# A change to a kernel

A Trainium2 kernel in raw Bass. Each change is traced through the code before it is run; then its result is given, and at the end why.

## The inputs

From the reference program:

~~~python
D_MODEL = 1024
BATCH = 1
SEQ = 1024
DEPTH = 1
CHUNK = 64
RNN_WIDTH = 1024
RNN_HEADS = 8
RNN_HEAD_DIM = RNN_WIDTH // RNN_HEADS
CONV_WIDTH = 4
LRU_C = 8.0
SGU_WIDTH = 1024
SGU_GROUPS = 8
SGU_GROUP_DIM = SGU_WIDTH // SGU_GROUPS
SGU_BLOCK = 2 * CHUNK
D_FF = 3 * D_MODEL
FFN_CONV_WIDTH = 3
N_BRANCHES = 2
N_MOD = 6
EPS = 1e-6
IN_COLS = 2 * RNN_WIDTH + 2 * SGU_WIDTH + N_BRANCHES * D_MODEL
kernel_name = "hybrid_rglru_sgu_convffn_block"
_drawn_inputs = setup_inputs
def setup_inputs(seed: int = 0) -> dict:
    key = jax.random.key(seed)
    ks = jax.random.split(key, 26)
    def nrm(k, shape, scale):
        return jax.random.normal(k, shape, jnp.float32) * scale
    a_c = jax.random.uniform(ks[12], (DEPTH, RNN_WIDTH), jnp.float32, 0.9, 0.999)
    s = a_c ** (1.0 / LRU_C)
    lru_lambda = jnp.log(s) - jnp.log1p(-s)
    return {
        "x": nrm(ks[0], (BATCH, SEQ, D_MODEL), 1.0),
        "c": nrm(ks[1], (BATCH, D_MODEL), 1.0),
        "w_ada": nrm(ks[2], (DEPTH, D_MODEL, N_MOD * D_MODEL), D_MODEL ** -0.5),
        "b_ada": nrm(ks[3], (DEPTH, N_MOD * D_MODEL), 0.02),
        "norm_mix_g": 1.0 + nrm(ks[4], (DEPTH, D_MODEL), 0.05),
        "w_in": nrm(ks[5], (DEPTH, D_MODEL, IN_COLS), D_MODEL ** -0.5),
        "rnn_conv_w": nrm(ks[6], (DEPTH, CONV_WIDTH, RNN_WIDTH), CONV_WIDTH ** -0.5),
        "rnn_conv_b": nrm(ks[7], (DEPTH, RNN_WIDTH), 0.02),
        "lru_w_a": nrm(ks[8], (DEPTH, RNN_HEADS, RNN_HEAD_DIM, RNN_HEAD_DIM), RNN_HEAD_DIM ** -0.5),
        "lru_b_a": nrm(ks[9], (DEPTH, RNN_WIDTH), 0.02),
        "lru_w_x": nrm(ks[10], (DEPTH, RNN_HEADS, RNN_HEAD_DIM, RNN_HEAD_DIM), RNN_HEAD_DIM ** -0.5),
        "lru_b_x": nrm(ks[11], (DEPTH, RNN_WIDTH), 0.02),
        "lru_lambda": lru_lambda,
        "sgu_ln_g": 1.0 + nrm(ks[13], (DEPTH, SGU_WIDTH), 0.05),
        "sgu_ln_b": nrm(ks[14], (DEPTH, SGU_WIDTH), 0.02),
        "sgu_w_s": nrm(ks[15], (DEPTH, SGU_GROUPS, SGU_BLOCK, SGU_BLOCK), SGU_BLOCK ** -0.5),
        "sgu_b_s": 1.0 + nrm(ks[16], (DEPTH, SGU_GROUPS, SGU_BLOCK), 0.1),
        "w_branch_a": nrm(ks[17], (DEPTH, RNN_WIDTH, D_MODEL), RNN_WIDTH ** -0.5),
        "w_branch_b": nrm(ks[18], (DEPTH, SGU_WIDTH, D_MODEL), SGU_WIDTH ** -0.5),
        "w_out": nrm(ks[19], (DEPTH, D_MODEL, D_MODEL), D_MODEL ** -0.5),
        "norm_ffn_g": 1.0 + nrm(ks[20], (DEPTH, D_MODEL), 0.05),
        "w_up": nrm(ks[21], (DEPTH, D_MODEL, 2 * D_FF), D_MODEL ** -0.5),
        "ffn_conv_w": nrm(ks[22], (DEPTH, FFN_CONV_WIDTH, 2 * D_FF), FFN_CONV_WIDTH ** -0.5),
        "ffn_conv_b": nrm(ks[23], (DEPTH, 2 * D_FF), 0.02),
        "w_down": nrm(ks[24], (DEPTH, D_FF, D_MODEL), D_FF ** -0.5),
        "norm_final_g": 1.0 + nrm(ks[25], (D_MODEL,), 0.05),
    }
def setup_inputs(seed=0):
    import zlib
    import numpy as np
    out = dict(_drawn_inputs(seed))
    spreads = {}
    factors = {'lru_b_a': 38.301,
     'lru_b_x': 8.0,
     'sgu_ln_g': 6.996,
     'sgu_ln_b': 28.588,
     'ffn_conv_b': 6.072,
     'rnn_conv_b': 3.577,
     'sgu_b_s': 3.564,
     'norm_ffn_g': 2.725}
    for name, (base, spread) in spreads.items():
        noise = np.random.default_rng([zlib.crc32(name.encode()), seed]).standard_normal(out[name].shape)
        drawn = base * np.exp(spread * noise) if base else spread * noise
        out[name] = __import__('jax').numpy.asarray(drawn.astype(out[name].dtype))
    for name, factor in factors.items():
        out[name] = (out[name] * factor).astype(out[name].dtype)
    return out
~~~

## The kernel

This version passes the check below. Parts that the changes do not touch are left out, as marked.

~~~python
from contextlib import ExitStack
import concourse.bass as bass
from concourse import mybir
F32 = mybir.dt.float32
F32R = mybir.dt.float32r
ALU = mybir.AluOpType
ACT = mybir.ActivationFunctionType
AX = mybir.AxisListType.X
P = 128
HALF = 512
EPS = 1e-6
LRU_C = 8.0
def build(nc, a, out):
    _, S, D = a["x"].shape
    KT = D // P
# ... lines 16 to 54 left out
    with ExitStack() as ctx:
# ... lines 56 to 71 left out
        QUAD = 8 * HALF * 4
        KH = KT // 2
# ... lines 74 to 94 left out
        ada_w = [place(f"ada_w{i}", [KT, HALF], F32, r, o * QUAD) for i, (r, o) in enumerate(
# ... lines 96 to 103 left out
        part_acc = [place(f"part_acc{i}", [HALF], F32, r, o + i % 2 * 4 * HALF) for i, (r, o) in enumerate(
# ... lines 105 to 113 left out
        vv = place("vv", [KT, S], F32, "X")
        tg = [place(f"tg{i}", [S], F32, "T", (1 + i) * TILE) for i in range(2)]
        ws_raw = place("ws_raw", [G, P], F32, "T", 1 * TILE)
        sbias = place("sbias", [G, P], F32, "H", 3 * QUAD + TILE)
        vhat = place("vhat", [G, P], F32, "H", 3 * QUAD + 2 * TILE)
        wsT = place("wsT", [G, P], F32, "H", 3 * QUAD + 3 * TILE)
        YA_AT = {"b11": ("H", 3), "b22": ("Y", 0), "t1": ("H", 0), "t2": ("H", 1), "t3": ("H", 2), "b21": ("Y", 2), "t4": ("Y", 1)}
        ya_quad = {part: quad(f"ya_{part}", r, o * QUAD) for part, (r, o) in YA_AT.items()}
        ya_raw = {part: place(f"ya_raw_{part}", [KH, HALF], F32, r, o * QUAD + QUAD // 2) for part, (r, o) in YA_AT.items()}
        ya_pair = [place("ya_pair0", [2, S], F32, "T", TILE), place("ya_pair1", [3, S], F32, "H", 3 * QUAD)[:, 0:3:2, :]]
        ma = place("ma", [KH, S], F32, "Y", 3 * QUAD)
        yb_split = [place(f"yb_split{k}", [2, S], F32R, "H", ((3 + k // 2) % 4) * QUAD + k % 2 * 2 * TILE) for k in range(KT)]
        merged_split = place("merged_split", [KT, 2, S], F32R, "MH")
        xT = place("xT", [KT, S], F32, "X")
        mt = place("mt", [S], F32, "T", 3 * TILE)
        to1q, to2q, to3q, to4q = (quad(f"to{i + 1}q", "MY", at * QUAD) for i, at in enumerate((3, 0, 1, 2)))
        to2_last = place("to2_last", [HALF], F32, "T", 3 * TILE)
        snap_o1, snap_o5 = (place(n, [HALF], F32, "T", TILE + i * 4 * HALF) for i, n in enumerate(("snap_o1", "snap_o5")))
        sq_o = place("sq_o", [S], F32, "T", 2 * TILE)
        ada_ring = [place(f"ada_ring{i}", [D], F32, "Y", QUAD + at * TILE) for i, at in enumerate((0, 1, 3))]
        ada_acc = place("ada_acc", [D], F32, "Y", QUAD + 2 * TILE)
        QC = 2 * P
        quarter_ring = [place(f"quarter_ring{i}", [QC], F32, "H", 3 * QUAD + i * 4 * QC) for i in range(4)]
        quarter_acc = place("quarter_acc", [QC], F32, "BD", 2 * KB)
        n22, n12 = (place(n, [KH, HALF], F32, "MH", (i + 1) * QUAD) for i, n in enumerate(("n22", "n12")))
        HID_AT = [("MH", 3 * QUAD), ("MH", 3 * QUAD + QUAD // 2), ("T", TILE), ("MH", 0)]
        hid = [place(f"hid{i}", [2, S], F32R, r, o) for i, (r, o) in enumerate(HID_AT)]
        hidw = [place(f"hidw{i}", [2, S], F32, r, o) for i, (r, o) in enumerate(HID_AT)]
        part_b = [place(f"part_b{i}", [2, HALF], F32R, r, o) for i, (r, o) in enumerate(HID_AT)]
        part_t = [place(f"part_t{i}", [2, HALF], F32R, r, o) for i, (r, o) in enumerate(HID_AT)]
        raw_t = [place(f"raw_t{i}", [2, HALF], F32, r, o) for i, (r, o) in enumerate(HID_AT)]
        part_3 = [place(f"part_3{i}", [2, HALF], F32R, r, o + TILE) for i, (r, o) in enumerate(HID_AT)]
        DK = 2
        D_SIZE = 2 * DK * HALF * 4
        D_AT = [("MY", 0), ("MY", 1), ("MH", 1), ("MH", 2), ("MH", 3), ("MY", 4), ("MY", 5),
                ("MH", 4), ("MH", 5), ("MY", 2), ("MY", 3), ("MY", 6), ("MY", 7), ("MH", 6)]
        D_FREED = (1, 1, 2, 3, 3, 4, 4, 5, 5, 6, 6, 7, 7)
        dq = [place(f"dq{i}", [2, DK, HALF], F32, r, o * D_SIZE) for i, (r, o) in enumerate(D_AT)]
        q = place("q", [S], F32, "T", 3 * TILE)
        sq = place("sq", [S], F32, "MY", 3 * QUAD)
        diag = place("diag", [NB, P], F32, "MY", 3 * QUAD + TILE)
        n11_rows, n21 = place("n11_rows", [KH, S], F32, "MH", 3 * QUAD), place("n21", [KH, HALF], F32, "T", TILE)
        n11 = n11_rows[:, :, 0:HALF]
        qf = place("qf", [S], F32, "MH", QUAD)
        sqf = [place(f"sqf{i}", [HALF], F32, "MH", QUAD + TILE + i * 4 * HALF) for i in range(4)]
        fin = place("fin", [KT, S], F32, "MY")
        otok = place("otok", [NB, D], F32, "MY", 8 * TILE)
        coff = [0]
        def const(name, shape, dt=F32):
            n = 4
            for d in shape:
                n *= d
            t = place(name, shape, dt, "C", coff[0])
            coff[0] += (n + 31) // 32 * 32
            return t
        pc = const("pc", [4 * P])
        ident = const("ident", [P])
        ones = const("ones", [P])
        mod = const("mod", [6 * KT])
        s1 = const("s1", [KT])
        s2 = const("s2", [KT])
        g1h = const("g1h", [KT])
        cact = const("cact", [KT])
        hba = const("hba", [KT])
        hbx = const("hbx", [KT])
        la4 = const("la4", [KT])
        la4n = const("la4n", [KT])
        lt = const("lt", [6, KT])
        rs = const("rs", [KT])
        stats = const("stats", [2, 6])
        mv = const("mv", [2])
        sd = const("sd", [1])
        ss = const("ss", [KT])
        eps_t = const("eps_t", [1])
        rsd = const("rsd", [1])
        dsh1 = const("dsh1", [KH])
        dsh = const("dsh", [KH])
        assert coff[0] <= 4 * KB + 512, coff[0]
        def C(name, i=0, n=1):
            c0 = col[name] + i
# ... lines 194 to 200 stand in the diff
            return t[:, :, :].rearrange("p h t -> p (h t)")
        def blocks(t):
            return t[:, :, :].rearrange("p h (b t) -> p (h b) t", t=P)
        consts_made, eps_made, param_T, param_col = sem("consts_made"), sem("eps_made"), sem("param_T"), sem("param_col")
        x_landed = [sem(f"x_landed{i}") for i in range(4)]
        rows_landed = [sem(f"rows_landed{i}") for i in range(2)]
        ada_landed = [[sem(f"ada_landed{p}_{i}") for i in range(2)] for p in range(4)]
        xT_psum, xT_copied = sem("xT_psum"), [sem("xT_copied_act"), sem("xT_copied_dve")]
        x_squared, x_root, x_diag, x_rbc = sem("x_squared"), sem("x_root"), sem("x_diag"), sem("x_rbc")
        vch, silu_t, cact_ready, lam_e, lru_consts = (sem(x) for x in ("vector_step", "silu_t", "cact_ready", "lam_e", "lru_consts"))
        rbc_kept, acc_ready, row_sum, row_ready, cols_ready, s1_ready, shift_ready = (
            sem(x) for x in ("rbc_kept", "acc_ready", "row_sum", "row_ready", "cols_ready", "s1_ready", "shift_ready"))
        tn_ready, norm_hi, norm_lo, spilled = sem("tn_ready"), sem("norm_hi"), sem("norm_lo"), sem("spilled")
        u_made, sum_hi, sum_lo = sem("u_made"), sem("sum_hi"), sem("sum_lo")
        f_hi, f_lo, used = sem("f_hi"), sem("f_lo"), sem("used")
        raw_land = [sem(f"raw_land{i}") for i in range(6)]
        s_made, snapped, joined = sem("s_made"), sem("snapped"), sem("joined")
        bd_landed, bd_hi, bd_lo, bd_done = (sem(x) for x in ("bd_landed", "bd_hi", "bd_lo", "bd_done"))
        tap0, conv_done, xc_hi, xc_lo = (sem(x) for x in ("tap0", "conv_done", "xc_hi", "xc_lo"))
        gelu_done, gates_read, ach, th_ready, w1_ready = (sem(x) for x in ("gelu_done", "gates_read", "scalar_step", "th_ready", "w1_ready"))
        m2_ready, msq_ready, tail_step, scanned, y_ready = (sem(x) for x in ("m2_ready", "msq_ready", "tail_step", "scanned", "y_ready"))
        ya_spilled = [sem(f"ya_spilled{i}") for i in range(2)]
        tg_ready, tg_spilled, tg_back = sem("tg_ready"), [sem(f"tg_spilled{i}") for i in range(2)], [sem(f"tg_back{i}") for i in range(2)]
        zv_ready, ws_landed, ws_masked, ws_psum, ws_ready = (sem(x) for x in ("zv_ready", "ws_landed", "ws_masked", "ws_psum", "ws_ready"))
        r_psum, sbias_ready = sem("r_psum"), sem("sbias_ready")
        v_psum, var_ready, sd_ready, vhat_ready, mix_psum, mixed_ready, zu_ready, yb_ready = (
            sem(x) for x in ("v_psum", "var_ready", "sd_ready", "vhat_ready", "mix_psum", "mixed_ready",
                             "zu_ready", "yb_ready"))
        kept_back, ya_hi, ya_lo = [sem(f"kept_back{i}") for i in range(2)], sem("ya_hi"), sem("ya_lo")
        yb_hi, yb_lo, ma_done, mb_done, mg_hi, mg_lo = (
            sem(x) for x in ("yb_hi", "yb_lo", "ma_done", "mb_done", "mg_hi", "mg_lo"))
        ring_landed, ring_used = [sem(f"ring_landed{s}") for s in range(4)], sem("ring_used")
        ada_sum, ada_psum, mod_ready = (
            sem(x) for x in ("ada_sum", "ada_psum", "mod_ready"))
        x2_ready, sq2_ready, q2_added = (sem(x) for x in ("x2_ready", "sq2_ready", "q2_added"))
        x2_half, sq2_half, q2_half = sem("x2_half"), sem("sq2_half"), sem("q2_half")
        half_done = sem("half_done")
        ss_ready, ss_root, diag_ready, rbc_ready, nt_ready = (
            sem(x) for x in ("ss_ready", "ss_root", "diag_ready", "rbc_ready", "nt_ready"))
        dsh_ready, t_made = sem("dsh_ready"), sem("t_made")
        tap0ab, taps_done = sem("tap0ab"), sem("taps_done")
        ga_ready, g_ready, hid_hi, hid_lo = (sem(x) for x in ("ga_ready", "g_ready", "hid_hi", "hid_lo"))
        part_raw, part_hi, part_lo = sem("part_raw"), sem("part_hi"), sem("part_lo")
        part_out = [sem(f"part_{n}_out") for n in ("b", "t", "3")]
        block_landed = [sem(f"block_landed{i}") for i in range(7)]
        tile_done, down_used, fin_ready, sqf_ready, qf_added = (
            sem(x) for x in ("tile_done", "down_used", "fin_ready", "sqf_ready", "qf_added"))
        o_psum, o_act, o_dve, stored = (sem(x) for x in ("o_psum", "o_act", "o_dve", "stored"))
        H = [slice(h * HALF, (h + 1) * HALF) for h in range(2)]
        HB = NB // 2
        SEQ = [("G", 0), ("G", 1)] + [("R", m) for m in range(KT)] + [("ZV", i) for i in range(4)]
        SEQ += [("G", g) for g in range(2, KT)] + [(kind, i) for kind in ("ZU", "A", "B", "O") for i in range(4)]
        NF = len(SEQ)
        IN_HI, IN_LO = 2 + 2 * KH, 4
        YA_SUMS = 4 * KH
        O_SUMS, O_PARTS = 2 * YA_SUMS, 8
        O_ORDER = ("t1", "t2", "t1_last", "t2_last", "t3", "t3_last", "t4", "t4_last")
        O_HIGH = ("t1", "t2", "t1_last", "t3", "t2_last", "t3_last", "t4", "t4_last")
        SEQ += [("U", u) for u in range(FT)]
        NP = FT // 2 - 2
        CHUNKS = [(c, c + DK) for c in range(0, NP, DK)]
        SEQ += [("M", 0)] + [("D", (KT // 2) * c + i) for c in range(len(CHUNKS)) for i in range(KT // 2)] + [("L", 0)]
        PLAIN = 2
        LATE = (PLAIN + 1, PLAIN + 3)
        ND = KT + KT * len(CHUNKS)
        assert CHUNKS[-1][1] == NP
        AT = {item: pos for pos, item in enumerate(SEQ)}
        BANKS = [(ps[2], ps[1]), (ps[0], ps[3])]
        V_BLOCK = {AT["G", 2 + b] if b < 6 else AT["ZU", b - 6]: b for b in range(NB)}
        ADA_AT = {AT["B", 0]: 2, AT["B", 1]: 3}
        SUMS_AT = {AT["B", 1]: 2, AT["B", 3]: 3}
        QUARTER_AT = {pos: V_BLOCK[pos] for pos in V_BLOCK}
        QUARTERS = 2 * D // QC
        EARLY = KT * QUARTERS
        assert QUARTERS == len(QUARTER_AT)
        def plain(item):
            return item[0] in "BML" or item in (("G", 0), ("O", 3)) or item[0] == "U" and item[1] < PLAIN
        def row_of(t):
            return t // 2 + KH * (t % 2)
        def left_of(item):
# ... lines 281 to 376 left out
        def _(sp):
# ... lines 378 to 385 left out
            def load_modulation(p):
                c0 = (D if p in SCALE_PARTS else 0) + p // 2 * HALF
                for i, k in enumerate((slice(0, KH), slice(KH, KT))):
                    sp.dma_start(ada_w[p][:, k, :], w_ada[:, k, c0:c0 + HALF]).then_inc(ada_landed[p][i], 16)
# ... lines 390 to 612 left out
        def _(pool):
# ... lines 614 to 617 left out
            nc.gpsimd.memset(ones[:, :], 1.0).then_inc(consts_made, 1)
# ... lines 619 to 638 left out
                    nc.gpsimd.tensor_tensor(s1, a12, a11, ALU.subtract).then_inc(s_made, 1)
            for pos in range(2, AT["B", 0]):
                m = prev_unit(pos, "R", 3)
                if m is not None:
                    pool.wait_ge(scanned, m + 1)
                weight_sums(SEQ[pos])
                if m is not None:
                    nc.gpsimd.tensor_tensor(ti[m % 2][:, :], ti[m % 2][:, :], gg[m % 2][:, :], ALU.mult).then_inc(y_ready, 1)
                if SEQ[pos] == ("ZV", 0):
                    pool.wait_ge(ws_landed, 16)
                    nc.gpsimd.affine_select(out=ws_raw[:, :, :], in_=ws_raw[:, :, :], compare_op=ALU.is_ge, fill=0.0, base=0,
                                            pattern=[[0, G], [-1, P]], channel_multiplier=1).then_inc(ws_masked, 1)
            weight_sums(("O", 2))
            for pos in range(NF + PLAIN, len(SEQ) - 1):
                if SEQ[pos][0] != "M":
                    weight_sums(SEQ[pos])
            for i in range(2 * KT - 1):
                h = i // KT
                pool.wait_ge(sqf_ready, i + 1)
                if i % KT == 0:
                    pool.wait_ge(sum_lo, IN_LO + O_PARTS + 4)
                    nc.gpsimd.tensor_copy(qf[:, H[h]], sqf[i % 4][:, :]).then_inc(qf_added, 1)
                else:
                    pool.wait_ge(qf_added, i)
                    nc.gpsimd.tensor_tensor(qf[:, H[h]], qf[:, H[h]], sqf[i % 4][:, :], ALU.add).then_inc(qf_added, 1)
        @block.tensor
        def _(pe):
            PRODUCTS = ((0, 0), (0, 1), (1, 0))
            def token_sums(psum, h, q=q):
                for j in range(HB):
                    last = nc.tensor.matmul(psum[:, j:j + 1], q[:, h * HALF + j * P:h * HALF + (j + 1) * P],
                                            ones[:, 0:1], start=True, stop=True)
                last.then_inc(ss_ready, 1)
            def norm_scale(h):
                pe.wait_ge(diag_ready, h + 1)
                nc.tensor.matmul(ps[3][:, h, :], ones[:, :],
                                 diag[:, HB * h:HB * h + HB, :].rearrange("p b t -> p (b t)"),
                                 start=True, stop=True).then_inc(rbc_ready, 1)
            def ready(n):
                pe.wait_ge(f_lo, n + 1)
            pe.wait_ge(consts_made, 3)
            def param_columns(t):
                n = sum(n for _, n in ROWS[t])
                return nc.tensor.transpose(ps[0][:, min(t, 1), t * P:t * P + n], prow[0:n, t, :], ident[0:n, 0:n])
            for i in range(NB):
                pe.wait_ge(x_landed[i // 2], 16)
                if i >= 3:
                    e = COPIER[i - 3]
                    pe.wait_ge(xT_copied[e], COPIER[:i - 2].count(e))
                for m in range(KT):
                    last = nc.tensor.transpose(blocks(ps[XSLOT[i % 3]])[:, m, :], xtok[:, i, m * P:(m + 1) * P], ident[:, :])
                last.then_inc(xT_psum, 1)
                if i == 3:
                    pe.wait_ge(rows_landed[0], 16 * len(ROWS[0]))
                    param_columns(0).then_inc(param_T, 1)
            pe.wait_ge(rows_landed[1], 16 * sum(len(r) for r in ROWS[1:]))
            for t in range(1, len(ROWS)):
                last = param_columns(t)
            last.then_inc(param_T, 1)
            pe.wait_ge(cact_ready, 1)
            def column_sums(acc, n, psum):
                for j in range(n):
                    last = nc.tensor.matmul(psum[:, j:j + 1], acc[:, j * P:(j + 1) * P], ones[:, 0:1], start=True, stop=True)
                return last
            ROW_IN = (ps[3], ps[2])
            COLS = ps[3][:, 1, :]
            def keep_busy(n, tile):
                for _ in range(n):
                    nc.tensor.matmul(COLS, ident[:, :], tile, start=True, stop=True)
            def modulation_rows(p, rows):
                for k in rows:
                    pe.wait_ge(ada_landed[p][k // KH], 16)
                    nc.tensor.matmul(ROW_IN[p][0:1, 0, :], cact[:, k:k + 1], ada_w[p][:, k, :],
                                     start=(k == PE_ROWS[p][0]), stop=False)
            def add_row(p):
                pe.wait_ge(acc_ready, p + 1)
                nc.tensor.matmul(ROW_IN[p][0:1, 0, :], ones[:, 0:1], part_acc[p][:, :], start=False, stop=True).then_inc(row_sum, 1)
            def row_to_columns(p):
                pe.wait_ge(row_ready, p + 1)
                for j in range(KH):
# ... lines 719 to 727 stand in the diff
            pe.wait_ge(x_diag, 1)
            for h in range(2):
                norm = nc.tensor.matmul(ps[1][:, h, :], ones[:, :],
                                        diag0[:, HB * h:HB * h + HB, :].rearrange("p b t -> p (b t)"),
                                        start=True, stop=True)
            norm.then_inc(x_rbc, 1)
            add_row(0)
            modulation_rows(1, PE_ROWS[1][:1])
            pe.wait_ge(param_col, len(ROWS))
            row_to_columns(0)
# ... lines 738 to 746 stand in the diff
                pe.wait_ge(*outputs_read(pos - 2, tile))
                now = pos - 1
                m, b, e = prev_unit(now, "R"), V_BLOCK[now] if now in V_BLOCK else None, SUMS_AT[now] if now in SUMS_AT else None
                if m is not None:
                    pe.wait_ge(gates_read, 2 * m + 1 + tile)
                if b is not None:
                    pe.wait_ge(mixed_ready if tile else vhat_ready, b + 1)
                if tile == 0 and SEQ[now] == ("ZV", 1):
                    pe.wait_ge(ws_ready, 1)
                if tile == 0 and SEQ[now] == ("ZV", 2):
                    pe.wait_ge(sbias_ready, 1)
                if tile == 0 and e is not None:
                    pe.wait_ge(mod_ready, QUARTERS + e - 1)
            def three(bank, left, lk, right, rk, first, last, onto=False):
                for w, x in PRODUCTS:
                    done = nc.tensor.matmul(bank, left[:, w, lk, :], right[:, x, rk, :],
                                            start=(first and w == 0 and x == 0), stop=(last and w == 1),
                                            skip_group_check=onto)
                return done
            def product7(bank, n, right, onto=False, row_ready=None):
                ready(n)
                for k in range(depth[n]):
                    if row_ready is not None and k in row_ready:
                        pe.wait_ge(*row_ready[k])
                    done = three(bank, wop[n % 4], k, right, k, not onto and k == 0, k == depth[n] - 1, onto)
                done.then_inc(used, 1)
            NORM_BLOCKS = (b11, t1q, t2q, b22, t3q, b21, t4q)
            YA_BLOCKS = tuple(ya_quad[part][:, :, :, :] for part in BLOCK_ORDER)
            UP_BLOCKS = (h11, v1q, v2q, h22, v3q, h21, v4q)
            def unit(pos, t_base=None, between=None, chunk=None):
                act_t, val_t = BANKS[pos % 2]
                item = SEQ[pos]
                n0, snaps = first_op[item], 3 * block_unit[item]
                resident = YA_BLOCKS if item[0] == "A" else UP_BLOCKS if item[0] == "U" else NORM_BLOCKS
                b11_, t1_, t2_, b22_, t3_, b21_, t4_ = resident if chunk is None else (dq[(7 * chunk + i) % len(dq)][:, :, :, :].bitcast(F32R) for i in range(7))
                def t_ready(i):
                    if t_base is not None:
                        pe.wait_ge(sum_lo, t_base + i)
                def landed(i):
                    if chunk is not None:
                        pe.wait_ge(block_landed[i], 16 * chunk + 32)
                    if item == ("A", 0):
                        pe.wait_ge(ya_lo, ya_made(BLOCK_ORDER[i]))
                def aside(w):
                    if between is not None:
                        between(pos, w)
                set_free(pos, 1)
                landed(0)
                product7(val_t[:, 0, :], n0, b11_)
                aside(1)
                set_free(pos, 0)
                t_ready(1)
                landed(1)
                product7(act_t[:, 1, :], n0 + 1, t1_)
                aside(2)
                pe.wait_ge(snapped, snaps + 1)
                t_ready(2)
                landed(2)
                product7(val_t[:, 0, :], n0 + 2, t2_, True)
                aside(3)
                pe.wait_ge(snapped, snaps + 2)
                landed(3)
                product7(act_t[:, 1, :], n0 + 3, b22_, True)
                aside(4)
                pe.wait_ge(snapped, snaps + 3)
                t_ready(3)
                landed(4)
                product7(val_t[:, 0, :], n0 + 4, t3_, True)
                landed(5)
                product7(act_t[:, 0, :], n0 + 5, b21_)
                pe.wait_ge(joined, snaps + 2)
                t_ready(4)
                landed(6)
                product7(val_t[:, 0, :], n0 + 6, t4_, True)
            def plain_unit(banks, n0, right, free, k_sem=None):
                for s, psum in enumerate(banks):
                    free(s)
                    for k in range(KT):
                        n = n0 + 2 * s + k // KH
                        if k % KH == 0:
# ... lines 827 to 839 left out
            def first_gates():
# ... lines 841 to 872 left out
                pe.wait_ge(shift_ready, 2)
# ... lines 874 to 879 left out
            def block_diag(m, banks):
# ... lines 881 to 883 left out
                for j in range(2):
                    for w, x in PRODUCTS:
                        for h in range(2):
                            last = nc.tensor.matmul(banks[j][:, h, :], bd_split[:, w, j, :], xc_split[:, x, H[h]],
                                                    start=(w == 0 and x == 0), stop=(w == 1))
                    last.then_inc(bd_done, 1)
            def between(pos, w):
# ... lines 891 to 894 left out
                if SEQ[pos] == ("ZV", 1) and w == 2:
                    pe.wait_ge(*outputs_read(pos - 1, 0))
                    pe.wait_ge(ws_masked, 1)
                    for g in range(G):
                        last = nc.tensor.transpose(blocks(past[0])[:, g, :], ws_raw[:, g, :], ident[:, :])
                    last.then_inc(ws_psum, 1)
                if SEQ[pos] == ("ZV", 2) and w == 2:
                    pe.wait_ge(*outputs_read(pos - 1, 0))
                    pe.wait_ge(ws_ready, 1)
                    for h in range(2):
                        last = nc.tensor.matmul(past[0][:, h, :], ones[:, :],
                                                wsT[:, 4 * h:4 * h + 4, :].rearrange("p g t -> p (g t)"), start=True, stop=True)
                    last.then_inc(r_psum, 1)
                if pos - 1 in QUARTER_AT:
                    j = QUARTER_AT[pos - 1]
                    if w == 2:
                        pe.wait_ge(*outputs_read(pos - 1, 1))
                        pe.wait_ge(*quarter_used(j, KT - 1))
                        column_sums(quarter_acc, QC // P, past[1][:, 0, 0:QC // P]).then_inc(ada_psum, 1)
                    if w == 4:
                        pe.wait_ge(mod_ready, j + 1)
                if pos in V_BLOCK:
                    b = V_BLOCK[pos]
                    if w == 1:
# ... lines 919 to 921 left out
                        for g in range(G):
                            last = nc.tensor.transpose(blocks(past[0])[:, g, :], vv[:, g, b * P:(b + 1) * P], ident[:, :])
                        last.then_inc(v_psum, 1)
                    if w == 4:
# ... lines 926 to 928 left out
                        for g in range(G):
                            last = nc.tensor.matmul(blocks(past[1])[:, g, :], vhat[:, g, :], wsT[:, g, :], start=True, stop=True)
                        last.then_inc(mix_psum, 1)
# ... lines 932 to 934 left out
            def branch_free(pos):
                def free(s):
                    set_free(pos, s)
                    if s == 1 and pos in SUMS_AT:
# ... lines 939 to 941 left out
                        column_sums(ada_acc, KT, BANKS[(pos - 1) % 2][0][:, 0, 0:KT]).then_inc(ada_psum, 1)
# ... lines 943 to 1110 left out
            def out_block(i):
# ... lines 1112 to 1122 left out
                for m in range(KT):
                    if i % HB == 0:
                        pe.wait_ge(fin_ready, KT * (i // HB) + m + 1)
                    last = nc.tensor.transpose(blocks(psum)[:, m, :], fin[:, m, i * P:(i + 1) * P], ident[:, :])
                last.then_inc(o_psum, 1)
# ... lines 1128 to 1145 left out
        def _(act):
# ... lines 1147 to 1171 left out
            for c in range(4):
# ... lines 1173 to 1183 left out
                if c == 1:
# ... lines 1185 to 1187 left out
                    nc.scalar.activation(cact[:, :], C("c", 0, KT), ACT.Tanh, scale=0.5).then_inc(silu_t, 1)
# ... lines 1189 to 1197 left out
            def row_copy(p):
                act.wait_ge(row_sum, p + 1)
                if p:
                    act.wait_ge(cols_ready, p)
# ... lines 1202 to 1228 left out
            act.wait_ge(shift_ready, 1)
# ... lines 1230 to 1235 left out
            act.wait_ge(shift_ready, 2)
# ... lines 1237 to 1672 left out
        def _(dve):
# ... lines 1674 to 1704 left out
            for i in range(NB):
# ... lines 1706 to 1708 left out
                if i == 3:
                    dve.wait_ge(silu_t, 1)
                    step(V.tensor_scalar(cact[:, :], cact[:, :], 1.0, 0.5, ALU.add, ALU.mult))
                    V.tensor_tensor(cact[:, :], cact[:, :], C("c", 0, KT), ALU.mult).then_inc(cact_ready, 1)
# ... lines 1713 to 1724 left out
                    step(V.tensor_scalar(lt[:, 3, :], lt[:, 3, :], 1.0 / (2 * j + 1), None, ALU.add))
            def log_end():
                step(V.tensor_tensor(lt[:, 3, :], lt[:, 3, :], lt[:, 1, :], ALU.mult))
                step(V.tensor_scalar(lt[:, 4, :], lam, 0.0, None, ALU.min))
                step(V.scalar_tensor_tensor(lt[:, 4, :], lt[:, 3, :], -2.0, lt[:, 4, :], ALU.mult, ALU.add))
                V.tensor_scalar(la4[:, :], lt[:, 4, :], LRU_C / 2, None, ALU.mult).then_inc(lru_consts, 1)
                V.tensor_scalar(la4n[:, :], lt[:, 4, :], -LRU_C / 2, None, ALU.mult).then_inc(lru_consts, 1)
                V.tensor_scalar(hba[:, :], C("lru_b_a", 0, KT), 0.5, None, ALU.mult).then_inc(lru_consts, 1)
                V.tensor_scalar(hbx[:, :], C("lru_b_x", 0, KT), 0.5, None, ALU.mult).then_inc(lru_consts, 1)
            def mod_pieces(p, ks):
                acc, mine = part_acc[p], [k for k in range(KT) if k not in PE_ROWS[p]]
                for k in ks:
                    dve.wait_ge(ada_landed[p][k // KH], 16)
                    if k == mine[0]:
                        ins = V.tensor_scalar(acc[:, :], ada_w[p][:, k, :], cact[:, k:k + 1], None, ALU.mult)
                    else:
                        ins = V.scalar_tensor_tensor(acc[:, :], ada_w[p][:, k, :], cact[:, k:k + 1], acc[:, :], ALU.mult, ALU.add)
                    if k == mine[-1]:
                        ins.then_inc(acc_ready, 1)
                    else:
                        step(ins)
            def mod_columns(p):
                dve.wait_ge(cols_ready, p + 1)
                c0 = (KT if p in SCALE_PARTS else 0) + p // 2 * KH
                return V.tensor_tensor(mod[:, c0:c0 + KH], ps[3][:, 1, KH * p:KH * p + KH], C("b_ada", c0, KH), ALU.add)
            def scale_columns(p):
                step(mod_columns(p))
                ins = modulation(s1, 1, "norm_mix_g", p // 2 * KH, p // 2 * KH + KH)
                ins.then_inc(s1_ready, 1)
                dve.wait_ge(s1_ready, p // 2 + 1)
            dve.wait_ge(cact_ready, 1)
            log_start()
            dve.wait_ge(x_root, 1)
            step(V.reciprocal(rs[:, :], rs[:, :]))
            V.tensor_tensor(diag0[:, :, :], ident[:, :].unsqueeze(1).to_broadcast([P, NB, P]),
                            rs[:, :].unsqueeze(2).to_broadcast([P, NB, P]), ALU.mult).then_inc(x_diag, 1)
            mod_pieces(0, (3, 5, 6, 7))
            def normed(k):
                if k == 0:
                    dve.wait_ge(rbc_kept, 1)
                    for e in range(2):
                        dve.wait_ge(xT_copied[e], COPIER.count(e))
                V.scalar_tensor_tensor(tn[:, k, :], x0T[:, k, :], s1[:, k:k + 1], rbc0[:, :], ALU.mult, ALU.mult).then_inc(tn_ready, 1)
            def norm_low(k):
                dve.wait_ge(norm_hi, k + 1)
                low = yq[:, 0:4:3, :, k, :] if k < KH else yq[:, 1:3, :, k - KH, :]
                V.scalar_tensor_tensor(low[:, :, 1, :], tn[:, k, :].rearrange("p (h t) -> p h t", t=HALF), mod[:, k:k + 1],
                                       low[:, :, 0, :].bitcast(F32), ALU.add, ALU.subtract).then_inc(norm_lo, 1)
            def u_sum(dst, x, y):
                V.tensor_tensor(dst, x, y, ALU.subtract).then_inc(u_made, 1)
            u_of = ((t1q, t1w[:, :, :]), (t2q, t2w[:, :, :]), (t3q, tn[:, 0:KH, H[1]]), (t4q, tn[:, KH:KT, H[0]]))
            def u_low(i):
                dst, src = u_of[i]
                if i in (0, 3):
                    dve.wait_ge(sum_hi, 1 if i == 0 else 2 + KH)
                if i < 2:
                    dve.wait_ge(u_made, 2 + i)
                if i in (0, 3):
                    V.tensor_tensor(dst[:, 1, :, :], src, dst[:, 0, :, :].bitcast(F32), ALU.subtract).then_inc(sum_lo, 1)
                else:
                    for k in range(KH):
                        bias = mod[:, KH + k:KH + k + 1] if i == 1 else dsh1[:, k:k + 1]
                        dve.wait_ge(sum_hi, (KH + 1) * (i - 1) + k + 2)
                        last = V.scalar_tensor_tensor(dst[:, 1, k, :], src[:, k, :], bias, dst[:, 0, k, :].bitcast(F32),
                                                      ALU.add, ALU.subtract)
                    last.then_inc(sum_lo, 1)
            mod_pieces(1, (0, 1, 2))
            log_terms(7, 6)
            scale_columns(0)
            mod_pieces(1, (6, 7))
            normed(0)
            lo(0)
            normed(1)
            mod_columns(1).then_inc(shift_ready, 1)
            lo(1)
            normed(2)
            norm_low(0)
            lo(2)
            norm_low(1)
            normed(3)
# ... lines 1805 to 1811 stand in the diff
            mod_pieces(3, range(2, KT))
            normed(4)
            mod_columns(3).then_inc(shift_ready, 1)
            lo(5)
            dve.wait_ge(shift_ready, 2)
            V.tensor_tensor(dsh1[:, :], mod[:, KH:KT], mod[:, 0:KH], ALU.subtract).then_inc(dsh_ready, 1)
            lo(6)
            norm_low(4)
            normed(5)
            lo(7)
            log_terms(5)
            norm_low(5)
            normed(6)
            normed(7)
            norm_low(6)
            norm_low(7)
            u_sum(t1w[:, :, :], tn[:, 0:KH, H[1]], tn[:, 0:KH, H[0]])
            dve.wait_ge(u_made, 1)
            u_sum(t2w[:, :, :], tn[:, KH:KT, H[1]], t1w[:, :, :])
            u_low(0)
            dve.wait_ge(u_made, 2)
            dve.wait_ge(norm_lo, KT)
            u_sum(tn[:, KH:KT, H[0]], tn[:, KH:KT, H[0]], t2w[:, :, :])
            log_terms(4)
            lo(8)
            lo(9)
            u_low(1)
            lo(10)
            u_sum(tn[:, 0:KH, H[1]], tn[:, KH:KT, H[1]], tn[:, 0:KH, H[1]])
            def conv(m, banks, weights, n):
                x, src = xc[m % 2], flat(banks[0])
                dve.wait_ge(tap0, m + 1)
                for d in range(1, CW):
                    if d == CW - 1:
                        weights(n)
                        dve.wait_ge(vch, middle)
                    tap = V.scalar_tensor_tensor(x[:, d:S], src[:, 0:S - d], C("rnn_conv_w", (CW - 1 - d) * KT + m), x[:, d:S],
                                                 ALU.mult, ALU.add)
                    if d < CW - 2:
                        step(tap)
                    elif d == CW - 2:
                        middle = step_number(tap)
                tap.then_inc(conv_done, 1)
            def block_diag_low(m):
                dve.wait_ge(bd_hi, m + 1)
                V.tensor_tensor(bd_split[:, 1, :, :], bd_raw[:, :, :], bd_split[:, 0, :, :].bitcast(F32),
                                ALU.subtract).then_inc(bd_lo, 1)
            def conv_low(m):
                dve.wait_ge(xc_hi, m + 1)
                V.tensor_tensor(xc_split[:, 1, :], xc[m % 2][:, :], xc_split[:, 0, :].bitcast(F32), ALU.subtract)\
                 .then_inc(xc_lo, 1)
            def gated_input(m):
                dve.wait_ge(gates_read, 2 * m + 2)
                V.scalar_tensor_tensor(ti[m % 2][:, :], ti[m % 2][:, :], 1.0, xc[m % 2][:, :], ALU.add, ALU.mult)\
                 .then_inc(w1_ready, 1)
            def decay_square(m):
                dve.wait_ge(th_ready, m + 1)
                V.scalar_tensor_tensor(m2[:, :], m2[:, :], 1.0, th[:, :], ALU.add, ALU.mult).then_inc(m2_ready, 1)
            def scan_input(m):
                dve.wait_ge(msq_ready, m + 1)
                dve.wait_ge(w1_ready, m + 1)
                V.tensor_tensor(ti[m % 2][:, :], ti[m % 2][:, :], m2[:, :], ALU.mult).then_inc(tail_step, 1)
            def scan(m):
                dve.wait_ge(tail_step, m + 1)
                V.tensor_tensor_scan(ti[m % 2][:, :], la_a[:, :], ti[m % 2][:, :], 0.0, ALU.mult, ALU.add).then_inc(scanned, 1)
            FIRST_OPS = ((), (0, 1), (), (2,), (3,), (4, 5), (6, 7))
            QUARTER_OPS = ((0,), (1, 2), (), (3,), (4,), (5,), (6, 7))
            def quarter_piece(j, k):
                n = KT * j + k
                w, before = quarter_ring[n % len(quarter_ring)], quarter_ring[(n - 1) % len(quarter_ring)]
                dve.wait_ge(ring_landed[n % len(quarter_ring)], 16 * (n // len(quarter_ring) + 1))
                if k == 0:
                    V.tensor_scalar(w[:, :], w[:, :], cact[:, 0:1], None, ALU.mult).then_inc(ring_used, 1)
                else:
                    dve.wait_ge(*quarter_used(j, k - 1))
                    if k == KT - 1 and j:
                        dve.wait_ge(ada_psum, j)
                    dst = quarter_acc if k == KT - 1 else w
                    V.scalar_tensor_tensor(dst[:, :], w[:, :], cact[:, k:k + 1], before[:, :], ALU.mult, ALU.add)\
                     .then_inc(ring_used, 1)
# ... lines 1892 to 1910 left out
            def mix_bias(bank):
                dve.wait_ge(r_psum, 1)
                dve.wait_ge(ws_landed, 32)
                for g in range(G):
                    last = V.scalar_tensor_tensor(sbias[:, g, :], blocks(bank)[:, g, :], C("sgu_ln_b", g), sbias[:, g, :],
                                                  ALU.mult, ALU.add)
                last.then_inc(sbias_ready, 1)
# ... lines 1918 to 2035 left out
            def ada_piece(e, k):
# ... lines 2037 to 2039 left out
                if k == 0:
                    if e > 2:
                        dve.wait_ge(ada_psum, QUARTERS + e - 2)
                    V.tensor_scalar(acc[:, :], w[:, :], cact[:, 0:1], None, ALU.mult).then_inc(ring_used, 1)
                else:
                    dve.wait_ge(ring_used, used_before)
                    V.scalar_tensor_tensor(acc[:, :], w[:, :], cact[:, k:k + 1], acc[:, :], ALU.mult, ALU.add)\
# ... lines 2047 to 2533 left out
~~~

## The check

Each version is built for the chip and then run in the instruction-level simulator with its race detector on. The run must end, and the outputs must be finite and agree with the reference within bounds. A version can fail by a data race, a semaphore race, a deadlock, NaN or inf, wrong values, a read of memory that it has not written, or a refusal by the build. The simulator fills memory that was never written with NaN and refuses most reads of bytes that still belong to an earlier tile. The race detector takes semaphore waits and drains, with what follows from them, as order. Queue order serves between TensorE's matmuls and transposes, except in the row-tile case below; on another engine it does not order a compute instruction's write after an earlier compute instruction's read, whatever the distance. It also counts as data races, when nothing orders them, two engines on one PSUM bank and 32-partition quadrant, reads included; two matmuls from different row tiles of one tiling mode into one bank and quadrant; and two Pool instructions in which different Q7 cores both read or both write the same 16 partitions, the cores being counted from each operand's start partition. A wait on an engine's compute instruction covers its earlier compute instructions. Most reads of SBUF or PSUM bytes last written under another tensor's name are refused, padding included.

## Change 1, to the kernel above

~~~diff
--- before.py
+++ after.py
@@ -194,7 +194,7 @@
             return pc[:, c0:c0 + n]
         XSLOT = (1, 2, 3)
         SCALE_PARTS = (0, 2)
-        PE_ROWS = ((0, 1, 2, 4), (3, 4, 5), (), ())
+        PE_ROWS = ((0, 1, 2, 4), (3, 4, 5), (0, 1), ())
         COPIER = (1, 1, 0, 1, 1, 1, 1, 1)
         ps = [ctx.enter_context(nc.psum_tensor(f"ps{i}", [P, 2, HALF], F32)) for i in range(4)]
         def flat(t):
@@ -719,9 +719,18 @@
                     last = nc.tensor.matmul(COLS[:, KH * p + j:KH * p + j + 1], mod_row[0:1, j * P:(j + 1) * P], ones[0:1, 0:1],
                                             start=True, stop=True)
                 last.then_inc(cols_ready, 1)
+            def piece_columns(p):
+                for k in PE_ROWS[p]:
+                    pe.wait_ge(ada_landed[p][k // KH], 16)
+                    for j in range(KH):
+                        nc.tensor.matmul(COLS[:, KH * p + j:KH * p + j + 1], ada_w[p][:, k, j * P:(j + 1) * P], cact[:, k:k + 1],
+                                         start=(k == PE_ROWS[p][0] and j == 0), stop=False, skip_group_check=True)
             def part_columns(p):
                 pe.wait_ge(acc_ready, p + 1)
-                column_sums(part_acc[p], KH, COLS[:, KH * p:KH * p + KH]).then_inc(cols_ready, 1)
+                for j in range(KH):
+                    last = nc.tensor.matmul(COLS[:, KH * p + j:KH * p + j + 1], part_acc[p][:, j * P:(j + 1) * P], ones[:, 0:1],
+                                            start=not PE_ROWS[p], stop=True, skip_group_check=True)
+                last.then_inc(cols_ready, 1)
             pe.wait_ge(xT_copied[1], COPIER[:6].count(1))
             keep_busy(1, xtok[:, 0, 0:HALF])
             modulation_rows(0, PE_ROWS[0])
@@ -738,9 +747,9 @@
             modulation_rows(1, PE_ROWS[1][1:])
             add_row(1)
             pe.wait_ge(s1_ready, 1)
+            keep_busy(1, ada_w[0][:, 0, :])
             row_to_columns(1)
-            pe.wait_ge(shift_ready, 1)
-            keep_busy(1, ada_w[0][:, 0, :])
+            piece_columns(2)
             def set_free(pos, tile):
                 if pos < 2:
                     return
@@ -1805,7 +1814,7 @@
             norm_low(2)
             norm_low(3)
             lo(3)
-            mod_pieces(2, range(KT))
+            mod_pieces(2, range(2, KT))
             mod_pieces(3, range(2))
             lo(4)
             scale_columns(2)
~~~

### Trace

1. The diff, hunk by hunk.
- Hunk 1: `PE_ROWS[2]` goes from `()` to `(0, 1)`. It is read by `mod_pieces` (`mine`), `piece_columns` and `part_columns`.
- Hunk 2: the new `piece_columns(p)` multiplies `ada_w[p][:, k, j*P:(j+1)*P]` by `cact[:, k:k+1]` into `COLS` = `ps[3][:, 1, :]`, columns `KH*p+j`, after waiting on `ada_landed`. `part_columns` replaces `column_sums` with its own loop, `start=not PE_ROWS[p]`, and increments `cols_ready` once.
- Hunk 3: `keep_busy(1, ada_w[0][:, 0, :])` moves ahead of `row_to_columns(1)`, `pe.wait_ge(shift_ready, 1)` is removed, and `piece_columns(2)` is added.
- Hunk 4: DVE `mod_pieces(2, range(2, KT))` replaces `range(KT)`.

2. Constants. KT = 8, KH = 4. `ps[3]` is `[P, 2, HALF]` fp32, so `ps[3][:, 1, :]` is 512 fp32, one 2 KiB bank, on 128 partitions. Part p owns columns 4p..4p+3: part 0 has 0-3, part 1 has 4-7, part 2 has 8-11, part 3 has 12-15. All share that bank and all four quadrants.

3. Hunks 1 and 4 on DVE. For p = 2, `mine` = [2, 3, 4, 5, 6, 7]. At k = 2, `k == mine[0]`, so `tensor_scalar` writes `part_acc[2]` afresh. At k = 4 the wait is `ada_landed[2][1] >= 16` and the op accumulates. At k = 7, `k == mine[-1]`, so `acc_ready` is incremented. Is the `acc_ready` count kept? It still rises once per part, in the order 0, 1, 2, 3, and `part_columns(2)` waits for 3. Rows 0 and 1 go to PE and rows 2-7 to DVE, so all eight rows are summed once. Two `step` calls vanish; `step` is defined in lines left out.

4. Operands of `piece_columns(2)`. The stationary operand is `ada_w[2][:, k, j*128:(j+1)*128]`, [128, 128] fp32 in SBUF; j = 3 ends at column 512 = HALF. The moving operand is `cact[:, k:k+1]`, [128, 1]. The output is [128, 1] in PSUM, column 8+j, and equals the sum over partitions of w·c, the quantity that DVE followed by the ones-matmul produced. Writers: `load_modulation` fills `ada_w[2][:, 0:4, :]` and increments `ada_landed[2][0]` by 16, which is waited for at k = 0 and k = 1. `cact` is covered by the earlier `pe.wait_ge(cact_ready, 1)`. Both reads are closed by those two waits.

5. Accumulation bits. The Trainium skill, "PSUM — Partial Sum Buffer", states that a `first_mm` matmul clears the written-bits, not the data, of the whole bank on the quadrants it writes, and that a matmul without it overwrites where the bit is clear and adds where it is set. At k = 0, j = 0, `start=True` clears the bank and writes column 8. At j = 1..3 columns 9-11 find clear bits and overwrite. At k = 1 all four add. `part_columns(2)` has `start=False` and adds if the bits survive. Does any `start=True` matmul hit this bank between the two? The call site of `part_columns(2)` is in lines left out. `part_columns(3)` has `start=True` and waits for `acc_ready >= 4`, later than the value 3 that part 2 needs, and columns 4-7 keep their data under the clear. The printed lines give no wrong value here.

6. The moved `keep_busy`. It writes all 512 columns of `COLS`, including 0-3, which DVE reads in `mod_columns(0)`. Is that read finished? `scale_columns(0)` runs `step(mod_columns(p))` and then `ins.then_inc(s1_ready, 1)` on a later DVE instruction, and PE has just passed `pe.wait_ge(s1_ready, 1)`. A wait on an engine's compute instruction covers its earlier compute instructions, so the read is ordered before the write. `row_to_columns(1)` then rewrites columns 4-7 with `start=True` in PE queue order, with a 1-row operand starting at partition 0 against `keep_busy`'s full row tile. Whether these count as different row tiles of one tiling mode is doubtful: the K = 1 matmul starts at row 0 and has another tile size. This stays a minor suspicion, not a finding.

7. The removed wait. In the old order PE ran `row_to_columns(1)`, then `pe.wait_ge(shift_ready, 1)`, then the next write to `COLS`. The first `shift_ready` increment is `mod_columns(1).then_inc(shift_ready, 1)`, the DVE instruction that reads `ps[3][:, 1, 4:8]` after `dve.wait_ge(cols_ready, 2)`. That wait therefore kept every later PE write to the bank behind this read.

8. The new order, with values. `row_to_columns(1)` ends with `last.then_inc(cols_ready, 1)`, taking `cols_ready` to 2. DVE is released to read columns 4-7. PE goes straight on to `piece_columns(2)`, whose only wait is `ada_landed[2][0] >= 16`, and issues eight matmuls into columns 8-11 of the same bank on all four quadrants. Is the DVE read ordered against them?
- Read before writes: this needs a PE wait on something that follows `mod_columns(1)`. `ada_landed[2][0]` is incremented by a DMA from the SP queue; any SP waits before `load_modulation(2)` are in lines left out. The printed PE waits before this point are `acc_ready >= 2`, `s1_ready >= 1` and `row_ready >= 2`. The first two come from DVE instructions ahead of `mod_columns(1)` (`mod_pieces(1, (6, 7))` and `scale_columns(0)`). The third comes from ACT and precedes `cols_ready` = 2, which the read itself needs.
- Writes before read: DVE waits for `cols_ready >= 2`, incremented by a matmul earlier than the eight, so it covers none of them.
Neither direction is closed by a printed line. The columns are disjoint, but the same page says that a different address in the same bank and quadrant still collides, and the check counts two engines on one bank and quadrant as a data race. This is a bank conflict between `piece_columns(2)` and `mod_columns(1)`.

9. Remaining places. Could the change deadlock? The only new wait is on `ada_landed[2][0]`, which DVE also waits on in `mod_pieces(2, ...)`; no printed line makes that DMA depend on later PE work. `shift_ready` still has two increments, and ACT waits for 1 and 2 and DVE for 2 as before. `cols_ready` still counts one per part. `part_columns(2)` writes after `acc_ready >= 3`, which comes from a DVE instruction later than `mod_columns(1)`, so that write is ordered. No space is added. `skip_group_check=True` is an argument that `three` already passes, so its name is accepted by the builder.

10. Weighing. The unordered pair of step 8 is present on every schedule, since no semaphore chain in the printed lines joins the eight new matmuls to the DVE read in either direction, and it falls early in the run, long before outputs are compared. Loss of the written-bits before `part_columns(2)` (step 5) and the row-tile question (step 6) are only possible and rank below it. The forecast is a failure by a PSUM bank race on `ps[3][:, 1, :]`.

Verdict before the run: it fails with a data race (chance of passing: 6 in 100).

### Result

The version failed with a data race.

~~~text
PsumBankConflict: PSUM bank conflict (core 0): DVE READ(ps3) and the earlier PE WRITE(ps3) both use PSUM bank 7, partitions 0-31, and nothing orders them: the earlier instruction is PE instruction #97 and engine DVE is only synchronized with PE instructions through #89.
Prior Instruction I-2715 :  PE Matmult out=[dt.float32@ps3_set+523:[[1024, 128], [1, 1]]] in=[dt.float32@cact_217_set+1:[[8, 128], [1, 1]], dt.float32@ada_w2_81_set+896:[[4096, 128], [1, 128]]] start_tensor_calc=False stop_tensor_calc=False tile_size=(128, 128) tile_position=(0, 0) 
Current Instruction I-14148 : DVE TensorTensor wait:S[cols_ready]>=2 out=[dt.float32@mod_213_set:[[48, 128], [1, 4]]] in=[dt.float32@ps3_set+516:[[1024, 128], [1, 4]], dt.float32@pc_210_set+128:[[512, 128], [1, 4]]] op=AluOpType.add  update:S[shift_ready]++1
~~~

## Trying a fix

Step 8 found this: `mod_columns(1)` reads `ps3` from 516 and `piece_columns(2)` writes 523 (column 11), both in bank 7; DVE covers PE only through #89, not #97. PE must wait for `shift_ready` 1, removed by hunk 3, after `row_to_columns(1)` and before `piece_columns(2)`.

~~~diff
--- before.py
+++ after.py
@@ -750,4 +750,5 @@
             keep_busy(1, ada_w[0][:, 0, :])
             row_to_columns(1)
+            pe.wait_ge(shift_ready, 1)
             piece_columns(2)
             def set_free(pos, tile):
~~~

The increment sits on the DVE read itself, so all eight matmuls come after it. No cycle arises: that read needs only `cols_ready` 2, which PE raises before waiting. Two risks rest on left-out lines: a `start=True` matmul in this bank before `part_columns(2)`, or a later writer over `ada_w[2]` that waits only for the DVE reads. The `keep_busy` move and the row split stay, and a pass is more likely than not. Chance of passing: 77 in 100.

The patched version passed the check.

The pass confirms that the restored wait orders the pair; the patched version was not run on a chip. It cures the fault: the eight matmuls, and all PE work behind them, now wait until that read is done. The forecast's "that read needs only `cols_ready` 2" is false: DVE passes earlier waits first, such as `dve.wait_ge(rbc_kept, 1)` in `normed(0)`. The run ended, so these close no cycle either. Its two risks were guesses at left-out lines. No run tested a hunk alone.

## Why change 1 failed

The deciding rule is in the check's text and in the Trainium skill, "PSUM — Partial Sum Buffer": two engines may not use one bank and quadrant unordered, even on disjoint columns. Before the change, the removed wait kept `keep_busy` behind this read. A chip would be harmed where the accesses overlap, since the page reports a collision error and wrong read data; this was not run on a chip.

The trace in hindsight. Step 8 decided the case, after step 7 tied the removed wait to `mod_columns(1)`. Step 8's list of the printed PE waits is incomplete: `cact_ready`, `x_diag` and `param_col`, among others, are printed before this point too. PE passes them before `cols_ready` reaches 2, which the read needs, so none of them orders it.

Steps 3, 5 and 8 rested in part on left-out lines: the definition of `step`, the call site of `part_columns(2)`, any SP waits before `load_modulation(2)`, and the line that raises `row_ready`. The message shows that no such SP wait orders the pair. Step 6 guessed on row tiles.

The patched version keeps the start flags, the moved `keep_busy` and the shorter `mod_pieces(2, ...)`, and it passes. So the written-bit doubt of step 5 and the row-tile doubt of step 6 are not faults in the simulator, which settles nothing about the chip.

To carry over. When a PE wait is removed or new matmuls are placed after a matmul that releases another engine's PSUM access, check that each PE write to that bank and quadrant is ordered against the access, as by a wait on that access's own increment. Disjoint columns give no protection.
